# A change to a kernel

A Trainium2 kernel in Tile. Each change is traced through the code before it is run; then its result is given, and at the end why.

## The inputs

From the reference program:

~~~python
D_MODEL = 1024
BATCH = 1
SEQ = 256
DEPTH = 2
HEAD_DIM = 64
ATT_HEADS = D_MODEL // HEAD_DIM
ATT_WIDTH = ATT_HEADS * HEAD_DIM
ROT_DIM = HEAD_DIM // 4
ROPE_THETA = 500000.0
DILATED_PATTERNS = ((128, 1), (512, 4), (2048, 16))
MAX_REACH = 2048
Q_BLOCK = 128
SSM_WIDTH = D_MODEL // 2
SSM_GROUP = 16
SSM_GROUPS = SSM_WIDTH // SSM_GROUP
SSM_STATE = 64
POOL_WIDTH = 2 * D_MODEL
POOL_WINDOWS = (2, 4, 8, 16)
POOL_GROUP = POOL_WIDTH // len(POOL_WINDOWS)
EVEN_IN = 4 * ATT_WIDTH + 2 * SSM_WIDTH
EVEN_OUT = ATT_WIDTH + SSM_WIDTH
ODD_IN = 2 * POOL_WIDTH
N_EVEN = (DEPTH + 1) // 2
N_ODD = DEPTH // 2
RMS_EPS = 1e-6
RET_HEAD_DIM = 128
RET_WIDTH = D_MODEL // 2
RET_HEADS = RET_WIDTH // RET_HEAD_DIM
HGRN_HEAD_DIM = 128
HGRN_WIDTH = D_MODEL - RET_WIDTH
HGRN_HEADS = HGRN_WIDTH // HGRN_HEAD_DIM
MIX_WIDTH = RET_WIDTH + HGRN_WIDTH
IN_WIDTHS = [RET_WIDTH] * 4 + [HGRN_WIDTH] * 5
IN_COLS = sum(IN_WIDTHS)
RET_CHUNK = 128
HGRN_CHUNK = 64
ROPE_BASE = 10000.0
def setup_inputs(seed=0):
    out = dict(first_inputs(seed))
    for name, value in second_inputs(seed + 1).items():
        if name != "x":
            out[name + "_2"] = value
    return out
def setup_inputs(seed=0):
    import zlib
    import numpy as np
    out = dict(_drawn_inputs(seed))
    spreads = {}
    factors = {'ssm_a_re': 8.0,
     'ssm_glu_b': 5.917,
     'norm1_g_2': 2.822,
     'ret_norm_g_2': 6.363,
     'hgrn_norm_g_2': 6.573,
     'lower_bounds_2': 8.0,
     'norm2_g_2': 4.292,
     'final_norm_g_2': 2.832}
    for name, (base, spread) in spreads.items():
        noise = np.random.default_rng([zlib.crc32(name.encode()), seed]).standard_normal(out[name].shape)
        drawn = base * np.exp(spread * noise) if base else spread * noise
        out[name] = __import__('jax').numpy.asarray(drawn.astype(out[name].dtype))
    for name, factor in factors.items():
        out[name] = (out[name] * factor).astype(out[name].dtype)
    return out
~~~

## The kernel

This version passes the check below. Parts that the changes do not touch are left out, as marked.

~~~python
import math
from contextlib import ExitStack
import numpy as np
import concourse.bass as bass
import concourse.tile as tile
from concourse import mybir
from concourse._compat import with_exitstack
F32 = mybir.dt.float32
F32R = mybir.dt.float32r
BF16 = mybir.dt.bfloat16
I32 = mybir.dt.int32
U8 = mybir.dt.uint8
AF = mybir.ActivationFunctionType
OP = mybir.AluOpType
MAGIC = 12582912.0
EPS = 1e-6
D = 1024
T = 256
LEVELS = (1, 2, 4, 8, 16, 32, 64)
class Space:
    def __init__(self, *sizes):
        self.sizes = sizes
        self.log = []
        self.plan = None
        self.hook = None
        self.at = 0
    def event(self, *e):
        self.log.append(e)
    def take(self, n, region):
        k = self.at
        self.at += 1
        self.event("take", k, n, region)
        return k, (self.plan[0][k] if self.plan else 0)
    def give(self, k):
        self.event("give", k)
        if self.hook:
            self.hook()
    def place(self, order=(), size_of=None):
# ... lines 39 to 56 left out
        for r, size in enumerate(self.sizes):
            live, boxes = [], [(-1, -1, 0, 0)] + (gaps if r else [])
            for k, (t, n, reg) in take.items():
                if reg != r:
                    continue
                live = [x for x in live if x[2] > t]
                at = 0
                for a, b, _ in sorted(live):
                    if a - at >= n:
                        break
                    at = max(at, b)
                assert at + n <= size, ("no space", r, at + n)
                live.append((at, at + n, end.get(k, last)))
                addr[k] = at
                boxes.append((t, end.get(k, last), at, at + n))
            B.append(np.array(boxes, dtype=np.int64))
        waddr, when = {}, {}
        nxt = 0
        def room(r, n, t, d, grid):
            size = self.sizes[r]
            busy = sorted((x[2], x[3]) for x in B[r][(B[r][:, 0] < d) & (B[r][:, 1] > t)])
            spots = [size - n] + [a - n for a, _ in reversed(busy)]
            if grid:
                spots = list(range(size - n, -1, -BLOCK)) + (spots if grid == 1 else [])
            for a in spots:
                if 0 <= a <= size - n and not any(x < a + n and a < y for x, y in busy):
                    return a
            return None
        for t in range(last):
            while nxt < len(order):
                w = order[nxt]
                n, d = size_of(w), done[w]
                for r in range(len(self.sizes)):
                    spot = room(r, n, t, d, GRID.get(w[0], 0))
                    if spot is not None:
                        break
                else:
                    assert used[w] > t, ("weight does not fit", w)
                    break
                waddr[w] = (r, spot)
                when.setdefault(t, []).append(w)
                B[r] = np.vstack([B[r], [[t, d, spot, spot + n]]])
                nxt += 1
        return addr, waddr, when
class Buf:
    def __init__(self, space, region, ap, shape, dt):
        self.space, self.base = space, ap
        self.n = int(np.prod(shape))
        self.k, self.a = space.take(self.n, region)
        self.set(shape, dt)
    def set(self, shape, dt):
        self.ap = view(self.base[:, self.a:self.a + self.n], shape, dt)
    def __getitem__(self, k):
        return self.ap[k]
    def free(self):
        self.space.give(self.k)
def view(ap, shape, dt):
    if dt is not F32 and dt is not F32R:
        ap = ap.bitcast(dt)
    if len(shape) > 1:
        names = "abcdefg"[:len(shape)]
        ap = ap.rearrange("p (%s) -> p %s" % (" ".join(names), " ".join(names)),
                          **{k: s for k, s in zip(names[1:], shape[1:])})
    return ap
TUNE = dict(ssm=0.8, h0=0.55, h1=1.0, pr=0, pl=0, hg=2.0, rs=0.3, ro=1.0, pre=3)
KM = 2
BLOCK = 2048
GRID = dict(w_gate_2=2, w_up_2=2, w_down_2=2, w_out_2=2, even_w_in=1, even_w_out=1, odd_w_in=1, odd_w_out=1, w_in_2=1)
SLAB = 31 * 1024
RSLAB = 14 * 1024 + 512
@with_exitstack
def tile_net(ctx, tc, A, out, phases, space, rspace):
    nc = tc.nc
    const = ctx.enter_context(tc.tile_pool(name="const", bufs=1))
    rpool = ctx.enter_context(tc.tile_pool(name="rpool", bufs=1))
    small = ctx.enter_context(tc.tile_pool(name="small", bufs=4))
    psum = ctx.enter_context(tc.tile_pool(name="psum", bufs=4, space=bass.MemoryType.PSUM))
    slab = const.tile([128, SLAB], F32, name="slab")
    second = [None, 0]
    ring = []
    def second_is(dt):
        if dt is F32R and second[1] is not dt:
            second[:] = [rpool.tile([128, RSLAB], F32R, tag="second", name="rslab"), dt]
            ring[:] = [[Buf(rspace, 0, second[0], [512], F32R) for _ in range(4)] for _ in range(2)]
        elif dt is F32:
            for b in sum(ring, []):
                b.free()
            second[:] = [rpool.tile([128, RSLAB], F32, tag="second", name="mslab"), dt]
            space.event("open")
            pump()
    def act(shape, dt=F32):
        if dt is F32R:
            return Buf(rspace, 0, second[0], shape, dt)
        if second[1] is F32:
            return Buf(space, 1, second[0], shape, dt)
        return Buf(space, 0, slab, shape, dt)
    def mm():
        return psum.tile([128, 512], F32, tag="mm", name="mm", bufs=4)
    def ax():
        return psum.tile([128, 512], F32, tag="ax", name="ax", bufs=4)
    held = []
    def work(shape, dt=F32):
        b = act(shape, dt)
        held.append(b)
        return b.ap
    W = {}
    def w_src(item):
        name, idx, lay, r0, r1, c0, c1 = item
        a = A[name]
        if lay == "pack":
            return a
        for k in idx:
            a = a[k]
        if lay == "pk":
            return a.rearrange("(p k) f -> p k f", p=128)[:, r0:r1, c0:c1]
        if lay == "kp":
            return a.rearrange("(k p) f -> p k f", p=128)[:, r0:r1, c0:c1]
        return a.rearrange("g (k p) f -> p g k f", p=128)[:, r0:r1]
    def pump():
        if space.plan is None:
            return
        _, waddr, when = space.plan
        for t in sorted(when):
            if t >= len(space.log):
                break
            for item in when.pop(t):
                src = w_src(item)
                shape = list(src.shape[1:])
                n = int(np.prod(shape))
                r, a = waddr[item]
                W[item] = view((second[0] if r else slab)[:, a:a + n], shape, F32)
                nc.sync.dma_start(W[item], src)
    space.hook = pump
    def weight(item):
        space.event("use", item)
        if space.plan is None:
            src = w_src(item)
            shape = list(src.shape[1:])
            return view(slab[:, 0:int(np.prod(shape))], shape, F32)
        pump()
        return W[item]
    def done(item):
        space.event("done", item)
        pump()
    def pack(name, w=None):
        w = weight(pack_item(name)) if w is None else w
        r, at = {}, 0
        for nm, shape in PACKS[name][0]:
            n = int(np.prod(shape))
            r[nm] = view(w[:, at:at + n], list(shape), F32)
            at += n
        return r
    bg = []
    def strand(g, rate):
        bg.append([g, rate, 0.0])
    def tick():
        for b in list(bg):
            b[2] += b[1]
            while b[2] >= 1.0:
                b[2] -= 1.0
                try:
                    next(b[0])
                except StopIteration:
                    bg.remove(b)
                    break
    def drain(*gs):
        while bg:
            tick()
        for g in gs:
            for _ in g:
                pass
    cnt = [0]
    pre = []
    def presplit(ph):
        if ph not in phases:
            return
        item = FIRST[ph]
        w = weight(halves(item)[0])
        for j in range(TUNE["pre"]):
            pre.append(split_(w[:, j, :]))
    def split(w):
        if pre:
            return pre.pop(0)
        if TUNE["pr"]:
            with tc.high_priority(TUNE["pr"]):
                return split_(w)
        return split_(w)
    def split_(w):
        n = w.shape[-1]
        hi, lo = (r[cnt[0] % 4].ap for r in ring)
        nc.scalar.activation(hi, w, AF.Copy)
        cnt[0] += 1
        e = nc.gpsimd if TUNE["pl"] and cnt[0] % TUNE["pl"] == 0 else nc.vector
        e.tensor_tensor(lo, w, hi, op=OP.subtract)
        return hi, lo
    def proj_tok(w, ks, xs, ps, first, last):
        for j, k in enumerate(ks):
            hi, lo = split(w[:, j, :])
            for i in range(2):
                s = slice(i * 128, i * 128 + 128)
                st, sp = first and j == 0, last and j == len(ks) - 1
                nc.tensor.matmul(ps[i], lhsT=xs[0][:, k, s], rhs=hi, start=st, stop=False)
                nc.tensor.matmul(ps[i], lhsT=xs[1][:, k, s], rhs=hi, start=False, stop=False)
                nc.tensor.matmul(ps[i], lhsT=xs[0][:, k, s], rhs=lo, start=False, stop=sp)
            tick()
    def proj_T(w, ks, xs, ps, first=True, last=True):
        for j, k in enumerate(ks):
            hi, lo = split(w[:, j, :])
            for c in range(4):
                o = ps[c // 2].rearrange("p (a t) -> p a t", a=2)[:, c % 2, :]
                s = slice(c * 128, c * 128 + 128)
                st = first and j == 0 and c % 2 == 0
                sp = last and j == len(ks) - 1
                nc.tensor.matmul(o, lhsT=hi[:, s], rhs=xs[0][:, k, :], start=st, stop=False, skip_group_check=True)
                nc.tensor.matmul(o, lhsT=hi[:, s], rhs=xs[1][:, k, :], start=False, stop=False, skip_group_check=True)
                nc.tensor.matmul(o, lhsT=lo[:, s], rhs=xs[0][:, k, :], start=False, stop=sp, skip_group_check=True)
            tick()
    def halves(item):
        name, idx, lay, r0, r1, c0, c1 = item
        m = (r0 + r1) // 2
        return [(name, idx, lay, r0, m, c0, c1), (name, idx, lay, m, r1, c0, c1)]
    def dense_tok(item, xs):
        ps = [mm(), mm()]
        for n, h in enumerate(halves(item)):
            proj_tok(weight(h), range(h[3], h[4]), xs, ps, n == 0, n == 1)
            done(h)
        return ps
    def dense_T(item, xs, ps):
        for n, h in enumerate(halves(item)):
            proj_T(weight(h), range(h[3], h[4]), xs, ps, n == 0, n == 1)
            done(h)
        return ps
    def dense_rows(item, xs, k0, ps, first, last):
        two = halves(item)
        w = [weight(h) for h in two]
        def part(n, j, hf):
            proj_tok(w[n][:, j:j + 1, hf * 512:hf * 512 + 512], [k0 + 2 * n + j], xs, [ps[0][hf], ps[1][hf]],
                     first and n == 0 and j == 0, last and n == 1 and j == 1)
        if last:
            for m in range(8):
                part(m // 2 % 2, m % 2, m // 4)
            for h in two:
                done(h)
        else:
            for m in range(8):
                part(m // 4, m // 2 % 2, m % 2)
                if m % 4 == 3:
                    done(two[m // 4])
    def sink(n):
        return small.tile([128, n], BF16, tag="sink", name="sink", bufs=1)
    def rstd_from(ss, n, width):
        v = small.tile([128, n], F32, tag=f"rv{n}", name="rv")
        nc.vector.tensor_scalar(v, ss, 1.0 / width, EPS, op0=OP.mult, op1=OP.add)
        r = small.tile([128, n], F32, tag=f"rr{n}", name="rr")
        nc.gpsimd.tensor_tensor(r, v, mhalf[:, 0:1].to_broadcast([128, n]), op=OP.pow)
        return r
    stats = []
    def rstd_of(ss):
        v = small.tile([128, 2], F32, tag="rv2", name="rv")
        nc.vector.scalar_tensor_tensor(v, ss[:, 0:2], EPS, ss[:, 2:4], op0=OP.add, op1=OP.add)
        r = small.tile([128, 2], F32, tag="rr2", name="rr")
        nc.gpsimd.tensor_tensor(r, v, mhalf[:, 0:1].to_broadcast([128, 2]), op=OP.pow)
        return r
    def square(acc, d, dve=False):
        if dve:
            nc.vector.scalar_tensor_tensor(sink(512), d, 1.0 / D, d, op0=OP.mult, op1=OP.mult, accum_out=acc)
        else:
            nc.scalar.activation(sink(512), d, AF.Square, scale=1.0 / 32, accum_out=acc)
    def x_piece(i, h, dve=False):
        if not stats:
            stats.append(small.tile([128, 4], F32, tag="xss", name="xss"))
        square(stats[0][:, 2 * h + i:2 * h + i + 1], xr[:, i, 512 * h:512 * h + 512], dve)
    def x_stats():
        if not stats:
            for h in range(2):
                for i in range(2):
                    x_piece(i, h, i == 1)
        return rstd_of(stats.pop())
    def x_add(i, h, y):
        s = slice(512 * h, 512 * h + 512)
        nc.vector.tensor_tensor(xr[:, i, s], xr[:, i, s], y, op=OP.add)
        x_piece(i, h)
    def diag(r):
        dg = [small.tile([128, 128], F32, tag="diag", name="diag", bufs=2) for _ in range(2)]
        for i in range(2):
            nc.vector.tensor_scalar(dg[i], ident, r[:, i:i + 1], None, op0=OP.mult)
        return dg
    def turned(gain, dg):
        hi = act([8, 256], F32R)
        lo = act([8, 256], F32R)
        for g in range(4):
            p = ax().rearrange("p (a t) -> p a t", a=2)
            for a in range(2):
                k = 2 * g + a
                for i in range(2):
                    nc.tensor.matmul(p[:, a, i * 128:i * 128 + 128], lhsT=xr[:, i, 128 * k:128 * k + 128], rhs=dg[i],
                                     start=True, stop=True, skip_group_check=True)
            for a in range(2):
                k = 2 * g + a
                nc.scalar.activation(hi[:, k, :], p[:, a, :], AF.Copy, scale=gain[:, k:k + 1])
                nc.vector.scalar_tensor_tensor(lo[:, k, :], p[:, a, :], gain[:, k:k + 1], hi[:, k, :],
                                               op0=OP.mult, op1=OP.subtract)
        return hi, lo
    def norm_T(gain):
        return turned(gain, diag(x_stats()))
    def raw_T(gain):
        xs = turned(gain, (ident, ident))
        return xs, x_stats()
    def silu2(outp, ps, shape):
        b = act([512])
        t = b.ap
        tv = t if len(shape) == 1 else t.rearrange("p (a b) -> p a b", a=shape[0])
        nc.scalar.activation(tv, ps, AF.Tanh, scale=0.5)
        nc.vector.scalar_tensor_tensor(outp, tv, 1.0, ps, op0=OP.add, op1=OP.mult)
        b.free()
    def post_add(ps, row):
        ss = small.tile([128, 4], F32, tag="yss", name="yss")
        t = work([4, 512])
        for h in range(2):
            for i in range(2):
# ... lines 377 to 381 left out
        for h in range(2):
            for i in range(2):
                s = slice(512 * h, 512 * h + 512)
                nc.vector.scalar_tensor_tensor(xr[:, i, s], t[:, 2 * h + i], r[:, i:i + 1], xr[:, i, s],
                                               op0=OP.mult, op1=OP.add)
                x_piece(i, h)
    xr = const.tile([128, 2, D], F32, name="xr")
    nc.sync.dma_start(xr, A["x"][0].rearrange("(i p) d -> p i d", p=128))
    ident = const.tile([128, 128], F32, name="ident")
    nc.gpsimd.dma_start(ident, A["ident"])
    gtile = const.tile([128, PACKS["pG"][1]], F32, name="gtile")
    gains = pack("pG", gtile)
    ones = const.tile([128, 128], F32, name="ones")
    nc.gpsimd.memset(ones, 1.0)
    mhalf = const.tile([128, 1], F32, name="mhalf")
    nc.vector.memset(mhalf, -0.5)
    def phase_A():
        V, G, S = nc.vector, nc.gpsimd, nc.scalar
# ... lines 400 to 405 left out
        def s16():
            return work([16])
        def vexp(x):
            y, n, r, u, o = s16(), s16(), s16(), s16(), s16()
# ... lines 410 to 424 left out
        V.tensor_tensor(th, aim, dt, op=OP.mult)
        V.tensor_scalar(n, th, 1.0 / (2 * math.pi), MAGIC, op0=OP.mult, op1=OP.add)
        V.tensor_scalar(n, n, MAGIC, None, op0=OP.subtract)
# ... lines 428 to 433 left out
        phi, ph, pl = s16(), s16(), s16()
# ... lines 435 to 437 left out
        V.tensor_scalar(ph, phi, big, big, op0=OP.add, op1=OP.subtract)
        V.tensor_tensor(pl, phi, ph, op=OP.subtract)
        V.tensor_tensor(t0, are, dt, op=OP.mult)
        rho = vexp(t0)
        def sincos(so, co, f, tmp):
            S.activation(so, f, AF.Sin, scale=6.2831845)
            S.activation(tmp, f, AF.Abs)
            S.activation(co, tmp, AF.Sin, scale=-6.2831845, bias=hpi[:, 0:1])
        hpi = work([1])
        V.memset(hpi, math.pi / 2)
        def chunk(col):
            return ("even_w_in", (0,), "kp", 0, 8, col, col + 512)
# ... lines 450 to 456 left out
            def table1(ct):
                f0, f1 = act([4, 256]), act([4, 256])
                for jj in range(4):
                    S.activation(f0[:, jj], trow, AF.Copy, scale=ph[:, 4 * ct + jj:4 * ct + jj + 1])
                V.tensor_scalar(f1.ap, f0.ap, MAGIC, MAGIC, op0=OP.add, op1=OP.subtract)
                f0v, f1v = (x.ap.rearrange("p a t -> p (a t)") for x in (f0, f1))
                G.tensor_tensor(f0v, f0v, f1v, op=OP.subtract)
                G.tensor_tensor(f1.ap, trow[:, None, :].to_broadcast([128, 4, 256]),
                                pl[:, 4 * ct:4 * ct + 4, None].to_broadcast([128, 4, 256]), op=OP.mult)
                G.tensor_tensor(f0v, f0v, f1v, op=OP.add)
                tab[ct] = (f0, f1)
            def table2(ct):
                f0, f1 = tab[ct]
                f0v, f1v = (x.ap.rearrange("p a t -> p (a t)") for x in (f0, f1))
                V.tensor_scalar(f1.ap, f0.ap, MAGIC, MAGIC, op0=OP.add, op1=OP.subtract)
                G.tensor_tensor(f0v, f0v, f1v, op=OP.subtract)
            def table3(ct):
                f0, f1 = tab[ct]
                sn, cs = act([4, 256]), act([4, 256])
                sincos(sn.ap, cs.ap, f0.ap, f1.ap)
                f0.free()
                f1.free()
                bp = act([2, 4, 128])
                for m, b in enumerate((b_re, b_im)):
                    G.tensor_tensor(bp[:, m].rearrange("p j (h n) -> p (j h) n", h=2),
                                    b[:, ct, :][:, None, :].to_broadcast([128, 8, 64]),
                                    bmask[:, :, None].to_broadcast([128, 8, 64]), op=OP.mult)
                tab[ct] = (sn, cs, bp)
            def rot(ct, jj):
                sn, cs, _ = tab[ct]
                return (x[:, jj][:, None, :].to_broadcast([128, 2, 256]) for x in (cs, sn))
            def enter(ct, jj):
                pb = ax().rearrange("p (a t) -> p a t", a=2)
                for m in range(2):
                    nc.tensor.matmul(pb[:, m, :], lhsT=tab[ct][2][:, m, jj], rhs=uT[:, ct, :], start=True, stop=True,
                                     skip_group_check=True)
                cb, sb = rot(ct, jj)
                ra, rb = act([2, 256]), act([2, 256])
                V.tensor_tensor(ra.ap, pb, cb, op=OP.mult)
                V.tensor_tensor(rb.ap, pb, sb, op=OP.mult)
                G.tensor_tensor(ra[:, 0], ra[:, 0], rb[:, 1], op=OP.add)
                G.tensor_tensor(ra[:, 1], ra[:, 1], rb[:, 0], op=OP.subtract)
                pend[ct, jj] = (ra, rb)
# ... lines 500 to 619 left out
        def qk_chunk(c, isq, dst):
            col = (0 if isq else 1024) + 512 * c
            ps = dense_tok(chunk(col), xs)
            for i in range(2):
# ... lines 624 to 629 left out
                t = [small.tile([128, 8, 8], F32, tag=f"rp{m}", name=f"rp{m}", bufs=2) for m in range(4)]
# ... lines 631 to 641 left out
        def v_chunk(c, dst):
            col = 2048 + 512 * c
            ps = dense_tok(chunk(col), xs)
            for i in range(2):
                S.activation(dst[:, i], ps[i], AF.Copy, scale=0.5)
        def gT_chunk(col, dst):
            ps = dense_T(chunk(col), xs, [mm(), mm()])
            for a in range(2):
                silu2(dst[:, 2 * a:2 * a + 2, :], ps[a].rearrange("p (a t) -> p a t", a=2), [2])
        def heads(qT, kT, vt, sgT, mo):
            nb = k2["nbias"]
            sc, tr = {}, {}
            def scores(ct, hh):
# ... lines 655 to 657 left out
                st = small.tile([128, 6], F32, tag="hst", name="hst")
# ... lines 659 to 674 left out
            def turn(ct, hh):
                pt = ax()
                s = sc.pop((ct, hh))
                for m in range(3):
                    nc.tensor.transpose(pt[:, 128 * m:128 * m + 128], s[:, 128 * m:128 * m + 128], ident)
                s.free()
                s = act([384])
                S.activation(s.ap, pt[:, 0:384], AF.Copy)
                tr[ct, hh] = s
# ... lines 684 to 712 left out
        def group(c, rest):
            qT, kT = act([4, 256]), act([4, 256])
            qk_chunk(c, True, qT)
            qk_chunk(c, False, kT)
            vt = act([2, 512])
            v_chunk(c, vt)
            sgT = act([4, 256])
            gT_chunk(3072 + 512 * c, sgT)
            mo = (act([4, 256], F32R), act([4, 256], F32R))
            return heads(qT, kT, vt, sgT, mo), mo
# ... lines 723 to 745 left out
    def phase_B():
        V = nc.vector
# ... lines 748 to 753 left out
        def axs():
            return [ax(), ax()]
# ... lines 756 to 774 left out
        def out_mm(g, z):
            item = ("odd_w_out", (0,), "kp", 4 * g, 4 * g + 4, 0, 1024)
            dense_rows(item, z, 0, yp, g == 0, g == 3)
            z[0].free()
            z[1].free()
# ... lines 780 to 822 left out
    def phase_C(L):
        V, G = nc.vector, nc.gpsimd
# ... lines 825 to 829 left out
        rh = small.tile([128, 2], F32, tag="rh", name="rh")
        V.tensor_scalar(rh, rx, 0.5, None, op0=OP.mult)
        rhv = small.tile([128, 2], F32, tag="rhv", name="rhv")
# ... lines 833 to 846 left out
        def chunk(n):
            return ("w_in_2", (L,), "kp", 0, 8, 512 * n, 512 * n + 512)
        def tok(n):
            return dense_tok(chunk(n), xs)
        lfh, lfl, kTT = [], [], []
        for d, n in enumerate((5, 6)):
# ... lines 853 to 856 left out
            for i in range(2):
                nc.scalar.activation(kk[:, i], ps[i], AF.Tanh, scale=rh[:, i:i + 1])
                if L == 0:
                    nc.scalar.activation(e[:, i], ps[i], AF.Abs, scale=rx[:, i:i + 1])
                    V.tensor_scalar(z[:, i], ps[i], rx[:, i:i + 1], 0.0, op0=OP.mult, op1=OP.min)
                else:
                    V.tensor_scalar(e[:, i], ps[i], rx[:, i:i + 1], -44.0, op0=OP.mult, op1=OP.max)
            nc.scalar.activation(e.ap, e.ap, AF.Exp, scale=-1.0)
# ... lines 865 to 868 left out
            V.tensor_tensor(z.ap, z.ap, e.ap, op=OP.subtract)
            nc.scalar.activation(lh.ap, z.ap, AF.Copy)
            V.tensor_tensor(ll.ap, z.ap, lh.ap, op=OP.subtract)
            V.tensor_scalar(kk.ap, kk.ap, -0.5, 0.5, op0=OP.mult, op1=OP.add)
            if L:
                V.tensor_tensor(kk.ap, kk.ap, lb[:, None, :].to_broadcast([128, 2, 512]), op=OP.mult)
            for i in range(2):
                p = ax().rearrange("p (c t) -> p c t", c=4)
                for m in range(4):
                    nc.tensor.transpose(p[:, m, :], kk[:, i, m * 128:m * 128 + 128], ident)
                nc.scalar.activation(kt[:, :, i * 128:i * 128 + 128], p, AF.Copy)
            z.free()
            kk.free()
# ... lines 882 to 888 left out
        qTT = act([4, 256])
        ps = dense_T(chunk(4), xs, [mm(), mm()])
        pr = ax()
        dg = diag(rx)
        for i in range(2):
            nc.tensor.matmul(pr[:, 128 * i:128 * i + 128], lhsT=ones, rhs=dg[i], start=True, stop=True,
                             skip_group_check=True)
        rrow = act([256])
        nc.scalar.activation(rrow.ap, pr[:, 0:256], AF.Copy)
        for a in range(2):
            q = act([2, 256])
# ... lines 900 to 909 left out
        PT = [act([4, 256]) for _ in range(2)]
# ... lines 911 to 914 left out
        def hgrn():
            for i in range(2):
                zs = []
                for hp in range(2):
                    E = []
                    for m in range(4):
                        e = act([2, 512])
                        for hh in range(2):
                            h = 2 * hp + hh
                            lh, ll = (lfh[0], lfl[0]) if m < 2 else (lfh[1], lfl[1])
                            p = ax()
                            s = slice(h * 128, h * 128 + 128)
                            nc.tensor.matmul(p, lhsT=lh[:, i, s], rhs=mf[:, m, 64 * i:64 * i + 512], start=True, stop=False)
                            nc.tensor.matmul(p, lhsT=ll[:, i, s], rhs=mf[:, m, 64 * i:64 * i + 512], start=False, stop=True)
# ... lines 929 to 931 left out
                    zk, zq = act([2, 7, 128]), act([2, 7, 128])
                    hs = slice(2 * hp, 2 * hp + 2)
                    ts = slice(i * 128, i * 128 + 128)
                    for m, (src, dst, half) in enumerate(((kTT[0], zk, 0), (qTT, zq, 1), (kTT[1], zk, 1), (qTT, zq, 0))):
                        for l, B in enumerate(LEVELS):
# ... lines 937 to 940 left out
                        yield
                    zf, zb = (zk128, zq128) if i == 0 else (zq128, zk128)
                    sf, sb = (kTT[0], qTT) if i == 0 else (qTT, kTT[1])
                    for m in range(2):
                        tq = slice(i * 128 + 64 * m, i * 128 + 64 * m + 64)
                        G.tensor_tensor(zf[:, hs, tq], E[m][:, :, 448 * i:448 * i + 64], sf[:, hs, tq], op=OP.mult)
                        G.tensor_tensor(zb[:, hs, tq], E[2 + m][:, :, 448 * i:448 * i + 64], sb[:, hs, tq], op=OP.mult)
# ... lines 948 to 954 left out
                    for hh in range(2):
                        nc.tensor.matmul(p[:, 128 * hh:128 * hh + 128], lhsT=kd[:, hh], rhs=qTT[:, 2 * hp + hh, ts],
                                         start=True, stop=True, skip_group_check=True)
                    dst = PT[i][:, hs, ts]
                    nc.scalar.activation(dst, p[:, 0:256].rearrange("p (h t) -> p h t", h=2), AF.Copy)
                    kd.free()
                    for l in range(7):
                        p = ax()
                        for hh in range(2):
                            nc.tensor.matmul(p[:, 128 * hh:128 * hh + 128], lhsT=zk[:, hh, l], rhs=zq[:, hh, l],
                                             start=True, stop=True, skip_group_check=True)
                        V.copy_predicated(dst, mk.bitcast(I32)[:, l, :][:, None, :].to_broadcast([128, 2, 128]),
                                          p[:, 0:256].rearrange("p (h t) -> p h t", h=2))
# ... lines 968 to 974 left out
            for j in range(2):
                p = ax()
                for h in range(4):
                    o = 1 - j
                    nc.tensor.matmul(p[:, 128 * h:128 * h + 128], lhsT=zk128[:, h, j * 128:j * 128 + 128],
                                     rhs=zq128[:, h, o * 128:o * 128 + 128], start=True, stop=True,
                                     skip_group_check=True)
                nc.scalar.activation(PT[j][:, :, o * 128:o * 128 + 128], p.rearrange("p (h t) -> p h t", h=4), AF.Copy)
            yield
        def hgrn_out():
            for i in range(2):
                p = ax()
                for h in range(4):
                    s = slice(h * 128, h * 128 + 128)
                    for j in range(2):
                        nc.tensor.matmul(p[:, s], lhsT=PT[j][:, h, i * 128:i * 128 + 128], rhs=hv[:, j, s],
                                         start=(j == 0), stop=(j == 1), skip_group_check=True)
                ss = small.tile([128, 1], F32, tag="hss", name="hss")
                nc.scalar.activation(sink(512), p, AF.Square, accum_out=ss)
# ... lines 994 to 1000 left out
        def to_mix(a, i, c0, g):
# ... lines 1002 to 1004 left out
            p = ax().rearrange("p (c t) -> p c t", c=4)
            ts = slice(i * 128, i * 128 + 128)
            for m in range(4):
                nc.tensor.transpose(p[:, m, :], a[:, m * 128:m * 128 + 128], ident)
            b = act([4, 128])
            V.scalar_tensor_tensor(b.ap, p, 0.5, g[:, :, None].to_broadcast([128, 4, 128]), op0=OP.mult, op1=OP.mult)
            nc.scalar.activation(mxh[:, c0:c0 + 4, ts], b.ap, AF.Copy)
            V.tensor_tensor(mxl[:, c0:c0 + 4, ts], b.ap, mxh[:, c0:c0 + 4, ts], op=OP.subtract)
            b.free()
        def silu_tok(n, dst):
            ps = tok(n)
            for i in range(2):
                t = act([512])
                nc.scalar.activation(t.ap, ps[i], AF.Tanh, scale=rh[:, i:i + 1])
                V.scalar_tensor_tensor(dst[:, i], t.ap, 1.0, ps[i], op0=OP.add, op1=OP.mult)
                t.free()
        strand(hgrn(), TUNE["hg"])
        pvs = tok(7)
        for i in range(2):
            nc.scalar.activation(hv[:, i], pvs[i], AF.Copy, scale=rhv[:, i:i + 1])
        def rope(n):
            ps = tok(n)
            xT = act([4, 256])
            for i in range(2):
                a, b = act([512]), act([512])
                t, t2 = act([4, 64]), act([4, 64])
                nc.scalar.activation(a.ap, ps[i], AF.Copy, scale=rx[:, i:i + 1])
                av = a.ap.rearrange("p (h c d) -> p h c d", c=2, d=64)
                bv = b.ap.rearrange("p (h c d) -> p h c d", c=2, d=64)
# ... lines 1034 to 1042 left out
                for m in range(4):
                    nc.tensor.transpose(p[:, m, :], b[:, m * 128:m * 128 + 128], ident)
                nc.scalar.activation(xT[:, :, i * 128:i * 128 + 128], p, AF.Copy)
                for x in (t, t2, a, b):
                    x.free()
# ... lines 1048 to 1052 left out
        RP = []
        dec = pack(f"pD{L}")["decay"]
        def ret_scores():
            RP.extend(act([4, 256]) for _ in range(2))
            for h in range(4):
                p = ax().rearrange("p (j t) -> p j t", j=2)
                for j in range(2):
                    nc.tensor.matmul(p[:, j, :], lhsT=rT[1][:, h, j * 128:j * 128 + 128], rhs=rT[0][:, h, :],
                                     start=True, stop=True, skip_group_check=True)
                for j in range(2):
                    V.tensor_tensor(RP[j][:, h, :], p[:, j, :], dec[:, h, j, :], op=OP.mult)
# ... lines 1064 to 1067 left out
        def ret_out():
            for i in range(2):
                p = ax()
                for h in range(4):
                    s = slice(h * 128, h * 128 + 128)
                    for j in range(2):
                        nc.tensor.matmul(p[:, s], lhsT=RP[j][:, h, i * 128:i * 128 + 128], rhs=rv[:, j, s],
                                         start=(j == 0), stop=(j == 1), skip_group_check=True)
                ss = small.tile([128, 4], F32, tag="ss4", name="ss4")
                a = act([4, 128])
# ... lines 1078 to 1094 left out
        for i in range(2):
            nc.scalar.activation(rv[:, i], ps[i], AF.Copy, scale=rx[:, i:i + 1])
        strand(ret_out(), TUNE["ro"])
        silu_tok(8, sgh)
        xs[0].free()
        xs[1].free()
        drain(hgrn_out())
        for b in PT + RP + [hv, zk128, zq128, sgh, sgr, rv]:
            b.free()
        pump()
        ps = [[mm(), mm()], [mm(), mm()]]
        for k in range(2):
            item = ("w_out_2", (L,), "kp", 4 * k, 4 * k + 4, 0, 1024)
            dense_rows(item, mix, 4 * k, ps, k == 0, k == 1)
        mix[0].free()
        mix[1].free()
        for h in range(2):
            for i in range(2):
                x_add(i, h, ps[i][h])
    def phase_M(L):
        V, G = nc.vector, nc.gpsimd
        second_is(F32)
        gain, wr = gains[f"norm2_g{L}"], gains[f"w_router{L}"]
        i32, tri = gains["iota32"], gains["tri"]
        V.tensor_tensor(wr, wr, gains[f"norm2_r{L}"][:, :, None].to_broadcast([128, 8, 32]), op=OP.mult)
        xT = act([8, 256])
        pl = ax()
        def logits(k):
            c = slice(32 * (k % 4), 32 * (k % 4) + 32)
            nc.tensor.matmul(pl[c, 0:256], lhsT=wr[:, k, :], rhs=xT[:, k, :], start=(k < 4), stop=(k > 3),
                             skip_group_check=True)
        for g in range(4):
            p = mm().rearrange("p (a t) -> p a t", a=2)
            for a in range(2):
                for i in range(2):
                    k = 2 * g + a
                    nc.tensor.transpose(p[:, a, i * 128:i * 128 + 128], xr[:, i, 128 * k:128 * k + 128], ident)
            if g < 3:
                nc.scalar.activation(xT[:, 2 * g:2 * g + 2, :], p, AF.Copy)
            else:
                V.tensor_copy(xT[:, 2 * g:2 * g + 2, :], p)
            if g == 2:
                for k in range(4):
                    logits(k)
        for k in range(4, 8):
            logits(k)
        r = x_stats()
        xT.free()
        lg = work([256])
        V.tensor_copy(lg, pl[:, 0:256])
        pt = ax()
        for i in range(2):
            nc.tensor.matmul(pt[:, 16 * i:16 * i + 16], lhsT=lg[:, 128 * i:128 * i + 128], rhs=gains["join"],
                             start=True, stop=True, skip_group_check=True)
        ptv = pt[:, 0:32].rearrange("p (i e) -> p i e", i=2)
        mx = small.tile([128, 2], F32, tag="mx", name="mx")
        V.tensor_reduce(mx, ptv, axis=mybir.AxisListType.X, op=OP.max)
        V.scalar_tensor_tensor(mx, mx, -1.0, r, op0=OP.mult, op1=OP.mult)
        af = small.tile([128, 2, 16], F32, tag="af", name="af", bufs=1)
        sm = small.tile([128, 2], F32, tag="sm", name="sm")
        for i in range(2):
            nc.scalar.activation(af[:, i], ptv[:, i], AF.Exp, scale=r[:, i:i + 1], bias=mx[:, i:i + 1],
                                 accum_out=sm[:, i:i + 1])
        V.reciprocal(sm, sm)
        V.tensor_tensor(af, af, sm[:, :, None].to_broadcast([128, 2, 16]), op=OP.mult)
        pa = ax()
        for i in range(2):
            nc.tensor.transpose(pa[0:16, 128 * i:128 * i + 128], af[:, i], ident)
        at = work([256])[0:16]
        V.tensor_copy(at, pa[0:16, 0:256])
        wk = work([256])[0:16]
        src = at
        for k in range(4):
            m8 = small.tile([16, 8], F32, tag="m8", name="m8")
            V.max(out=m8, in_=src)
            V.match_replace(out=wk, in_to_replace=m8, in_values=src, imm_value=-1.0)
            src = wk
        pp = ax()
        for i in range(2):
            nc.tensor.transpose(pp[:, 16 * i:16 * i + 16], wk[:, 128 * i:128 * i + 128], ident[0:16, 0:16])
        sel = small.tile([128, 2, 16], F32, tag="sel", name="sel", bufs=1)
        V.tensor_scalar(sel, pp[:, 0:32].rearrange("p (i e) -> p i e", i=2), 0.0, None, op0=OP.is_lt)
        pc = ax()
        nc.tensor.matmul(pc[:, 0:32], lhsT=tri, rhs=sel.rearrange("p i e -> p (i e)"), start=True, stop=False,
                         skip_group_check=True)
        nc.tensor.matmul(pc[:, 16:32], lhsT=ones, rhs=sel[:, 0], start=False, stop=True, skip_group_check=True)
        pos = small.tile([128, 2, 16], F32, tag="pos", name="pos", bufs=1)
        V.tensor_tensor(pos, pc[:, 0:32].rearrange("p (i e) -> p i e", i=2), sel, op=OP.mult)
        xe = act([8, 512])
        def gather(gr, e0, e1, ks):
            n, m = 32 * (e1 - e0), len(ks)
            p = ax()
            for j, k in enumerate(ks):
                for i in range(2):
                    nc.tensor.matmul(p[:, n * j:n * j + n], lhsT=xr[:, i, k::8], rhs=gr[:, i, :],
                                     start=(i == 0), stop=(i == 1), skip_group_check=True)
            d = xe[:, ks[0]:ks[0] + m, 32 * e0:32 * e1]
            if m == 1 and ks[0] % 2:
                nc.scalar.activation(d[:, 0], p[:, 0:n], AF.Copy, scale=gain[:, ks[0]:ks[0] + 1])
            else:
                V.tensor_tensor(d, p[:, 0:n * m].rearrange("p (k c) -> p k c", k=m),
                                gain[:, ks[0]:ks[0] + m, None].to_broadcast([128, m, n]), op=OP.mult)
        g0 = act([2, 4, 32])
        V.tensor_tensor(g0.ap, pos[:, :, 0:4, None].to_broadcast([128, 2, 4, 32]),
                        i32[:, None, None, :].to_broadcast([128, 2, 4, 32]), op=OP.is_equal)
        V.tensor_tensor(g0.ap, g0.ap, r[:, :, None, None].to_broadcast([128, 2, 4, 32]), op=OP.mult)
        g0v = g0.ap.rearrange("p i e c -> p i (e c)")
        gather(g0v, 0, 4, range(0, 2))
        gather(g0v, 0, 4, range(2, 4))
        ohs = act([2, 16, 32])
        gr = act([2, 16, 32])
        af5 = small.tile([128, 2, 16], F32, tag="af5", name="af5", bufs=1)
        V.tensor_scalar(af5, af, 0.5, None, op0=OP.mult)
        for i in range(2):
            V.tensor_tensor(ohs[:, i], pos[:, i, :, None].to_broadcast([128, 16, 32]),
                            i32[:, None, :].to_broadcast([128, 16, 32]), op=OP.is_equal)
            G.tensor_tensor(gr[:, i], ohs[:, i], r[:, i:i + 1, None].to_broadcast([128, 16, 32]), op=OP.mult)
            G.tensor_tensor(ohs[:, i], ohs[:, i], af5[:, i, :, None].to_broadcast([128, 16, 32]), op=OP.mult)
        grv = gr.ap.rearrange("p i e c -> p i (e c)")
        yb = act([1024])
        G.memset(yb.ap, 0.0)
        y = None
        for e in range(16):
            es = slice(32 * e, 32 * e + 32)
            pgu = []
            for nm in ("w_gate_2", "w_up_2"):
                p = ax()
                for k0 in range(0, 8, KM):
                    if e == 0 and nm == "w_gate_2" and k0 < 4:
                        gather(g0v, 0, 4, range(k0 + 4, k0 + 6))
                    item = (nm, (L, e), "pk", k0, k0 + KM, 0, 1024)
                    w = weight(item)
                    for k in range(KM):
                        for c in range(4):
                            kk = k0 + k
                            nc.tensor.matmul(p[32 * c:32 * c + 32, 0:256], lhsT=xe[:, kk, es],
                                             rhs=w[:, k, 256 * c:256 * c + 256], start=(kk == 0), stop=(kk == 7),
                                             skip_group_check=True)
                    done(item)
                pgu.append(p)
            if e == 0:
                g0.free()
            if e == 2:
                for k in range(8):
                    gather(grv[:, :, 128:512], 4, 16, [k])
                gr.free()
            t, h = act([256]), act([256])
            nc.scalar.activation(t.ap, pgu[0][:, 0:256], AF.Tanh, scale=0.5)
            V.scalar_tensor_tensor(t.ap, t.ap, 1.0, pgu[0][:, 0:256], op0=OP.add, op1=OP.mult)
            V.tensor_tensor(h.ap, t.ap, pgu[1][:, 0:256], op=OP.mult)
            p = ax()
            for a in range(2):
                nc.tensor.transpose(p[:, 128 * a:128 * a + 128], h[:, 128 * a:128 * a + 128], ident)
            hT = act([2, 128])
            V.tensor_copy(hT.ap, p[:, 0:256].rearrange("p (a t) -> p a t", a=2))
            t.free()
            h.free()
            p = ax()
            for k0 in range(0, 8, KM):
                item = ("w_down_2", (L, e), "kp", k0, k0 + KM, 0, 1024)
                w = weight(item)
                for k in range(KM):
                    kf = k0 + k
                    cc, a = kf // 2, kf % 2
                    for c in range(4):
                        nc.tensor.matmul(p[32 * c:32 * c + 32, 0:256], lhsT=hT[:, a, 32 * cc:32 * cc + 32],
                                         rhs=w[:, k, 256 * c:256 * c + 256], start=(kf == 0), stop=(kf == 7),
                                         skip_group_check=True)
                done(item)
            hT.free()
            b = yb
            for c in range(4):
                q = slice(32 * c, 32 * c + 32)
                if c % 2:
                    nc.scalar.activation(b[q, 256 * c:256 * c + 256], p[q, 0:256], AF.Copy)
                else:
                    V.tensor_copy(b[q, 256 * c:256 * c + 256], p[q, 0:256])
            p = ax()
            for i in range(2):
                for c in range(4):
                    nc.tensor.matmul(p[32 * c:32 * c + 32, 128 * i:128 * i + 128], lhsT=ohs[:, i, e, :], rhs=ident,
                                     start=True, stop=True, skip_group_check=True)
            sT = act([256])
            nc.scalar.activation(sT.ap, p[:, 0:256], AF.Copy)
            if y is None:
                y = [[mm(), mm()], [mm(), mm()]]
            for i in range(2):
                for hf in range(2):
                    nc.tensor.matmul(y[i][hf], lhsT=sT[:, 128 * i:128 * i + 128], rhs=b[:, 512 * hf:512 * hf + 512],
                                     start=(e == 0), stop=(e == 15))
            sT.free()
        for hf in range(2):
            for i in range(2):
                x_add(i, hf, y[i][hf])
        for b in [yb, xe, ohs] + held:
            b.free()
        held[:] = []
        space.event("close")
    for ph in phases:
        pump()
        if ph == ("B" if "B" in phases else phases[0]):
            nc.scalar.dma_start(gtile, A["pG"])
        for b in held:
            b.free()
        held[:] = []
        if ph[0] in "ABC":
            second_is(F32R)
        if ph == "A":
            phase_A()
        elif ph == "B":
            phase_B()
        elif ph[0] == "C":
            phase_C(int(ph[1]))
        elif ph[0] == "M":
            phase_M(int(ph[1]))
        elif ph == "F":
            frow = pack("pF")["final_norm_g"]
            r = x_stats()
            for i in range(2):
                nc.vector.scalar_tensor_tensor(xr[:, i], xr[:, i], r[:, i:i + 1], frow, op0=OP.mult, op1=OP.mult)
                nc.sync.dma_start(out[0, i * 128:i * 128 + 128, :], xr[:, i])
            done(pack_item("pF"))
    if phases[-1] != "F":
        nc.sync.dma_start(out[0].rearrange("(i p) d -> p i d", p=128), xr)
def pack_item(name):
    return (name, (), "pack", 0, 0, 0, 0)
def _packs():
    p = {}
    p["pA"] = [("pre_norm0", (8,)), ("ssm_a_re", (16,)), ("ssm_a_im", (16,)), ("ssm_log_dt", (16,)), ("trow", (256,)),
               ("ssm_b_re", (4, 64)), ("ssm_b_im", (4, 64)), ("ssm_c_re", (16, 16)), ("ssm_c_im", (16, 16)),
               ("bmask", (8,)), ("ssm_d", (4,)), ("ssm_glu_b", (4,)), ("ropc", (2, 8)), ("rops", (2, 8))]
    p["pA2"] = [("nbias", (384,)), ("post_norm0", (1024,))]
    p["pB"] = [("pre_norm1", (8,)), ("pool_scale", (16,)), ("icnt", (4, 16)), ("post_norm1", (1024,))]
    for L in range(2):
        p[f"pE{L}"] = [("hmat", (4, 576))] + ([("lower0", (512,)), ("lower1", (512,))] if L else [])
        p[f"pH{L}"] = [("hmask", (7, 128))]
        p[f"pR{L}"] = [("rotc", (2, 64)), ("rots", (2, 64))]
        p[f"pD{L}"] = [("decay", (4, 2, 256))]
    p["pG"] = [("iota32", (32,)), ("tri", (128,)), ("join", (16,))]
    for L in range(2):
        p["pG"] += [(f"norm1_g{L}", (8,)), (f"ret_norm_g{L}", (4,)), (f"hgrn_norm_g{L}", (4,)),
                    (f"norm2_g{L}", (8,)), (f"norm2_r{L}", (8,)), (f"w_router{L}", (8, 32))]
    p["pF"] = [("final_norm_g", (1024,))]
    return {k: (v, sum(int(np.prod(s)) for _, s in v)) for k, v in p.items()}
PACKS = _packs()
# ... lines 1340 to 1370 left out
def _split_items(p):
    for ph in "ABC":
        for k in [k for k in p if k[0] == ph]:
            r = []
            for w in p[k]:
                name, idx, lay, r0, r1, c0, c1 = w
                if lay in ("pk", "kp") and name != "ssm_glu_w":
                    m = (r0 + r1) // 2
                    r += [(name, idx, lay, r0, m, c0, c1), (name, idx, lay, m, r1, c0, c1)]
                else:
                    r.append(w)
            p[k] = r
    return p
PLAN = _split_items(_plan())
FIRST = {"B": ("odd_w_in", (0,), "kp", 0, 8, 0, 512)}
FIRST.update({f"C{L}": ("w_in_2", (L,), "kp", 0, 8, 2560, 3072) for L in range(2)})
PHASES = ("A", "B", "C0", "M0", "C1", "M1", "F")
def w_floats(item):
    name, idx, lay, r0, r1, c0, c1 = item
    if lay == "pack":
        return PACKS[name][1]
    return (r1 - r0) * (2048 if lay == "g" else c1 - c0)
def build(nc, aps, out, phases):
    import concourse.bacc as bacc
    space = Space(SLAB, RSLAB)
    nc0 = bacc.Bacc("TRN2", target_bir_lowering=False, num_devices=1)
    aps0 = {k: nc0.dram_tensor(a.tensor.name, a.shape, F32, kind="ExternalInput").ap() for k, a in aps.items()}
    out0 = nc0.dram_tensor("out0", out.shape, F32, kind="ExternalOutput").ap()
    tc0 = tile.TileContext(nc0)
    tc0.__enter__()
    rspace = Space(RSLAB)
    tile_net(tc0, aps0, out0, phases, space, rspace)
    order = [w for ph in phases for w in PLAN[ph]]
    real, rreal = Space(SLAB, RSLAB), Space(RSLAB)
    real.plan = space.place(order, w_floats)
    rreal.plan = rspace.place()
    with tile.TileContext(nc) as tc:
        tile_net(tc, aps, out, phases, real, rreal)
def _constants():
# ... lines 1410 to 1418 left out
    def tiles(a):
        return np.ascontiguousarray(a.reshape(2, 128, -1).transpose(1, 0, 2))
# ... lines 1421 to 1441 left out
    for l, B in enumerate(LEVELS):
# ... lines 1443 to 1445 left out
        mid2 = (second // B) * B
        cs = slice(64 * l + 64, 64 * l + 128)
        hm[0, :, cs] = (r > first[None]) & (r < mid1[None])
        hm[1, :, cs] = (r >= mid2[None]) & (r <= second[None])
        hm[2, :, cs] = (r >= mid2[None]) & (r < second[None])
        hm[3, :, cs] = (r >= first[None]) & (r < mid1[None])
        same = (s[:, None] // (2 * B)) == (s[None, :] // (2 * B))
# ... lines 1453 to 1462 left out
def joined(a, name):
    return np.concatenate([a[k].reshape(128, -1) for k, _ in PACKS[name][0]], axis=1)
def _layout(inputs):
    a = {k: np.ascontiguousarray(v) for k, v in inputs.items()}
    def states(v):
        return np.ascontiguousarray(v[0].reshape(16, 2, 64).transpose(1, 2, 0).reshape(128, 16))
# ... lines 1469 to 1475 left out
    def every(v):
        return np.broadcast_to(v.reshape(1, -1), (128, v.size))
# ... lines 1478 to 1501 left out
def kernel(**inputs):
# ... lines 1503 to 1507 left out
    for name, a in arrays.items():
        feed[f"in_{name}_dram"] = a
        aps[name] = nc.dram_tensor(f"in_{name}_dram", a.shape, mybir.dt.from_np(a.dtype), kind="ExternalInput").ap()
    out = nc.dram_tensor("out_0_dram", (1, T, D), F32, kind="ExternalOutput").ap()
# ... lines 1512 to 1515 left out
~~~

## The check

Each version is built for the chip and then run in the instruction-level simulator with its race detector on. The run must end, and the outputs must be finite and agree with the reference within bounds. A version can fail by a data race, a semaphore race, a deadlock, NaN or inf, wrong values, a read of memory that it has not written, or a refusal by the build. The simulator fills memory that was never written with NaN and refuses most reads of bytes that still belong to an earlier tile. Tile gives a tile its slot at its first write; tiles of one tag take their slots in the order in which the code first writes them, while other ready work may be reordered; a deadlock over slots is found when the kernel is built. The race detector takes semaphore waits and drains, with what follows from them, as order. Queue order serves between TensorE's matmuls and transposes, except in the row-tile case below; on another engine it does not order a compute instruction's write after an earlier compute instruction's read, whatever the distance. It also counts as data races, when nothing orders them, two engines on one PSUM bank and 32-partition quadrant, reads included; two matmuls from different row tiles of one tiling mode into one bank and quadrant; and two Pool instructions in which different Q7 cores both read or both write the same 16 partitions, the cores being counted from each operand's start partition. A wait on an engine's compute instruction covers its earlier compute instructions. Most reads of SBUF or PSUM bytes last written under another tensor's name are refused, padding included.

## Change 1, to the kernel above

~~~diff
--- before.py
+++ after.py
@@ -122,8 +122,8 @@
 KM = 2
 BLOCK = 2048
 GRID = dict(w_gate_2=2, w_up_2=2, w_down_2=2, w_out_2=2, even_w_in=1, even_w_out=1, odd_w_in=1, odd_w_out=1, w_in_2=1)
-SLAB = 31 * 1024
-RSLAB = 14 * 1024 + 512
+SLAB = 32 * 1024 + 256
+RSLAB = 15 * 1024
 @with_exitstack
 def tile_net(ctx, tc, A, out, phases, space, rspace):
     nc = tc.nc
@@ -1140,12 +1140,13 @@
             logits(k)
         r = x_stats()
         xT.free()
-        lg = work([256])
-        V.tensor_copy(lg, pl[:, 0:256])
+        lg = act([256])
+        V.tensor_copy(lg.ap, pl[:, 0:256])
         pt = ax()
         for i in range(2):
             nc.tensor.matmul(pt[:, 16 * i:16 * i + 16], lhsT=lg[:, 128 * i:128 * i + 128], rhs=gains["join"],
                              start=True, stop=True, skip_group_check=True)
+        lg.free()
         ptv = pt[:, 0:32].rearrange("p (i e) -> p i e", i=2)
         mx = small.tile([128, 2], F32, tag="mx", name="mx")
         V.tensor_reduce(mx, ptv, axis=mybir.AxisListType.X, op=OP.max)
@@ -1160,9 +1161,9 @@
         pa = ax()
         for i in range(2):
             nc.tensor.transpose(pa[0:16, 128 * i:128 * i + 128], af[:, i], ident)
-        at = work([256])[0:16]
+        bufs = [act([256]) for _ in range(2)]
+        at, wk = (b[0:16] for b in bufs)
         V.tensor_copy(at, pa[0:16, 0:256])
-        wk = work([256])[0:16]
         src = at
         for k in range(4):
             m8 = small.tile([16, 8], F32, tag="m8", name="m8")
@@ -1172,6 +1173,8 @@
         pp = ax()
         for i in range(2):
             nc.tensor.transpose(pp[:, 16 * i:16 * i + 16], wk[:, 128 * i:128 * i + 128], ident[0:16, 0:16])
+        for b in bufs:
+            b.free()
         sel = small.tile([128, 2, 16], F32, tag="sel", name="sel", bufs=1)
         V.tensor_scalar(sel, pp[:, 0:32].rearrange("p (i e) -> p i e", i=2), 0.0, None, op0=OP.is_lt)
         pc = ax()
@@ -1211,8 +1214,6 @@
             G.tensor_tensor(gr[:, i], ohs[:, i], r[:, i:i + 1, None].to_broadcast([128, 16, 32]), op=OP.mult)
             G.tensor_tensor(ohs[:, i], ohs[:, i], af5[:, i, :, None].to_broadcast([128, 16, 32]), op=OP.mult)
         grv = gr.ap.rearrange("p i e c -> p i (e c)")
-        yb = act([1024])
-        G.memset(yb.ap, 0.0)
         y = None
         for e in range(16):
             es = slice(32 * e, 32 * e + 32)
@@ -1262,13 +1263,8 @@
                                          skip_group_check=True)
                 done(item)
             hT.free()
-            b = yb
-            for c in range(4):
-                q = slice(32 * c, 32 * c + 32)
-                if c % 2:
-                    nc.scalar.activation(b[q, 256 * c:256 * c + 256], p[q, 0:256], AF.Copy)
-                else:
-                    V.tensor_copy(b[q, 256 * c:256 * c + 256], p[q, 0:256])
+            yv = act([256])
+            V.tensor_copy(yv.ap, p[:, 0:256])
             p = ax()
             for i in range(2):
                 for c in range(4):
@@ -1278,17 +1274,20 @@
             nc.scalar.activation(sT.ap, p[:, 0:256], AF.Copy)
             if y is None:
                 y = [[mm(), mm()], [mm(), mm()]]
-            for i in range(2):
-                for hf in range(2):
-                    nc.tensor.matmul(y[i][hf], lhsT=sT[:, 128 * i:128 * i + 128], rhs=b[:, 512 * hf:512 * hf + 512],
-                                     start=(e == 0), stop=(e == 15))
+            for hf in range(2):
+                for i in range(2):
+                    for a in range(2):
+                        q = slice(64 * hf + 32 * a, 64 * hf + 32 * a + 32)
+                        nc.tensor.matmul(y[i][hf][:, 256 * a:256 * a + 256], lhsT=sT[q, 128 * i:128 * i + 128],
+                                         rhs=yv[q, :], start=(e == 0 and a == 0), stop=(e == 15),
+                                         skip_group_check=True)
+            yv.free()
             sT.free()
         for hf in range(2):
             for i in range(2):
                 x_add(i, hf, y[i][hf])
-        for b in [yb, xe, ohs] + held:
+        for b in [xe, ohs]:
             b.free()
-        held[:] = []
         space.event("close")
     for ph in phases:
         pump()
~~~

### Trace

1. The hunks in order.
   - SLAB goes from 31744 to 33024 floats, and RSLAB from 14848 to 15360 floats.
   - `lg` becomes an `act` buffer, freed after the two join matmuls.
   - `at` and `wk` come from two `act([256])` buffers, freed after the `pp` transposes.
   - The `yb` buffer and its memset are removed.
   - The four quadrant copies into `yb` become one `V.tensor_copy(yv.ap, p[:, 0:256])`.
   - The four 128-row combine matmuls become eight 32-row ones, over `hf`, `i`, `a`. They write column halves of the `mm` banks `y[i][hf]` from partitions `q` of `sT` and `yv`.
   - The final free list drops `yb` and `held`.

2. Space. SLAB takes 33024*4 = 132096 bytes and the second slab 15360*4 = 61440, together 193536.
   - In `const`, `xr` takes 8192, `ident` 512, `ones` 512 and `mhalf` 4, or 32 padded. `gtile` holds 176 + 2*288 = 752 floats, 3008 bytes. The running total is 205792.
   - In `small`, `sink` takes 1024, `diag` 2*512 = 1024, and the four `rp` tags 4*2*256 = 2048. The total is 209888.
   - The visible little tags, padded to 32 bytes and with four buffers, are: `rv2`, `rr2`, `rh`, `rhv`, `mx`, `sm`, `xss`, `yss`, `ss4`, `hss`, `hst` and `m8`, 128 bytes each, so 1536. `af`, `sel`, `pos` and `af5` add 512. One- and four-wide `rv` and `rr` variants would add about 512. The total is 212448.
   - The Trainium skill (SBUF) gives about 208 KiB usable. The visible sum fits with about 400 bytes to spare. Tags in left-out lines could alter it, so the sum shows no refusal but is tight.

3. `lg`. The writer is `V.tensor_copy(lg.ap, pl[:, 0:256])`, and the readers are the two join matmuls through `lg[:, ...]`, which `Buf.__getitem__` supports. `lg.free()` only gives the range back to `Space`. Later users write the same Tile tensor, `second[0]`, so Tile's access history orders them behind the matmul reads. This closes.

4. `at` and `wk`. The generator gives `b[0:16]`, a 16-partition access pattern over 256 columns. `at` is filled before `V.max`. `wk` is written by the first `match_replace` before it becomes `src` at k=1. The last reader is the pair of `pp` transposes, traced before the frees. The shapes equal the old ones. This closes.

5. `held`. Are any held buffers lost by removing `+ held` from the end of `phase_M`? The phase loop runs `for b in held: b.free()` and clears the list before each phase. The three removed `work` calls were the only ones printed in `phase_M`, so nothing is left to free there. This closes.

6. `yv`. Each expert's `p` receives matmuls for c = 0..3 at partitions 32c..32c+31, columns 0..255, with kf from 0 to 7. All 128 partitions and 256 columns are written before the copy. The copy reads PSUM on VectorE and writes fp32 to SBUF, which is legal. Removing the memset is sound, since no zero block is now read.

7. Arithmetic of the combine. Group c = 2*hf + a holds output columns 256c..256c+255.
   - hf=0, a=0 uses q = 0..31 and columns 0..255 of `y[i][0]`. With a=1, q = 32..63 and columns 256..511.
   - hf=1, a=0 uses q = 64..95. With a=1, q = 96..127.
   - `sT` has `ohs` for expert e transposed at each quadrant, so quadrant c supplies the same 32 slots by token. The values agree with the old block-diagonal product.

8. Flags. At e=0, `start` is set only for a=0. That clears the bank's bits on all four output quadrants and writes columns 0..255. The a=1 matmul finds columns 256..511 clear and overwrites. At e=7 both halves accumulate, and at e=15 `stop` is set. In program order this is correct, so the flags close if the two instructions really complete one after the other.

9. Do they? Each contraction is 32 rows, starting at partition 0, 32, 64 or 96. The Trainium skill (TensorE) says that the row tile position follows from where the operands start in SBUF, and that such matmuls in distinct row groups run concurrently. The first pair at e=0, i=0, hf=0 is:
   - row tile 0, reading `sT[0:32, 0:128]` and `yv[0:32]`, writing `y[0][0][:, 0:256]`;
   - row tile 32, reading `sT[32:64, 0:128]` and `yv[32:64]`, writing `y[0][0][:, 256:512]`.
   Each output covers 128 partitions, hence all four quadrants. `y[0][0]` is one [128, 512] fp32 tile, exactly one 2 KiB bank. Disjoint columns do not separate them.

10. Is there a wait between them? Both depend on the same two producers, the VectorE copy into `yv` and the ScalarE copy into `sT`. The first matmul already waits for those, and nothing from another engine is traced between a=0 and a=1. Between two TensorE instructions there is only queue order, and the check excepts row tiles from what queue order serves. The Trainium skill (PSUM) records that writes from different row tiles of one tiling mode into one bank and quadrant raise a collision. The tiling mode is the same for both: 32 rows by 128 columns.

11. Could the loop order separate the pair? The innermost loop is `a`, so the two row tiles of a bank are adjacent. At hf=1, tiles 64 and 96 meet in `y[i][1]` in the same way. The middle trip e=7 and the last, e=15, repeat it. The pair is unordered at the first expert of M0.

12. Other row-tiled or column-tiled places. The existing gate, up, down and `sT` matmuls use full 128-row contractions into different column quadrants, so they bring no second row tile. The new reads of `yv` and `sT` are ordered behind their writers, and `yv.free()` is as harmless as `lg.free()`.

13. Weighing. The data flow and flags give the intended numbers in order, and the space is tight but fits on what is printed. The certain fault is the pair of row tiles 0 and 32 in one bank and all its quadrants, met at e=0 on every schedule. A space refusal is only a remote possibility resting on unseen tags. The forecast is a data race on the banks of `y`.

Verdict before the run: it fails with a data race (chance of passing: 4 in 100).

### Result

The version failed with a data race.

~~~text
PsumBankConflict: PSUM bank conflict (core 0): PE WRITE(mm_5549) and the earlier PE WRITE(mm_5549) both use PSUM bank 6, partitions 0-31, and nothing orders them: the earlier instruction is PE instruction #3200 and engine PE is only synchronized with PE instructions through #3196. PSUM collision: two Tensor Engine matmuls from different row tiles (stationary operands at SBUF partitions 0 and 32, tiling mode 32x128) write the same PSUM bank quadrant (partitions 0-127 and 0-127) without ordering. The PE array runs different row tiles of one tiling mode concurrently; on trn2 this is NRT error 1004 (PSUM_COLLISION) at 4 or more fp32 columns per matmul and silently wrong sums at 1-2 columns.
Prior Instruction I-5553 :  PE Matmult wait:S[Activation_49]>=613 out=[dt.float32@mm_5549_set:[[512, 128], [1, 256]]] in=[dt.float32@mslab_5304_set+4096:[[15360, 32], [1, 256]], dt.float32@mslab_5304_set+6400:[[15360, 32], [1, 128]]] start_tensor_calc=True stop_tensor_calc=False tile_size=(32, 128) tile_position=(0, 0) 
Current Instruction I-5554 :  PE Matmult out=[dt.float32@mm_5549_set+256:[[512, 128], [1, 256]]] in=[dt.float32@mslab_5304_set+495616:[[15360, 32], [1, 256]], dt.float32@mslab_5304_set+497920:[[15360, 32], [1, 128]]] start_tensor_calc=False stop_tensor_calc=False tile_size=(32, 128) tile_position=(32, 0) 
~~~

## Trying a fix

Step 9 already names this fault: instructions I-5553 and I-5554, stationary partitions 0 and 32, tiling mode 32x128, both write bank 6 as mm_5549, `y[0][0]`. A repair can give each row tile its own bank, so index `y` by row tile and halve it by `i`.

~~~diff
--- before.py
+++ after.py
@@ -1274,11 +1274,11 @@
             nc.scalar.activation(sT.ap, p[:, 0:256], AF.Copy)
             if y is None:
-                y = [[mm(), mm()], [mm(), mm()]]
+                y = [mm() for _ in range(4)]
             for hf in range(2):
                 for i in range(2):
                     for a in range(2):
                         q = slice(64 * hf + 32 * a, 64 * hf + 32 * a + 32)
-                        nc.tensor.matmul(y[i][hf][:, 256 * a:256 * a + 256], lhsT=sT[q, 128 * i:128 * i + 128],
-                                         rhs=yv[q, :], start=(e == 0 and a == 0), stop=(e == 15),
+                        nc.tensor.matmul(y[2 * hf + a][:, 256 * i:256 * i + 256], lhsT=sT[q, 128 * i:128 * i + 128],
+                                         rhs=yv[q, :], start=(e == 0 and i == 0), stop=(e == 15),
                                          skip_group_check=True)
             yv.free()
@@ -1286,5 +1286,8 @@
         for hf in range(2):
             for i in range(2):
-                x_add(i, hf, y[i][hf])
+                for a in range(2):
+                    s = slice(512 * hf + 256 * a, 512 * hf + 256 * a + 256)
+                    V.tensor_tensor(xr[:, i, s], xr[:, i, s], y[2 * hf + a][:, 256 * i:256 * i + 256], op=OP.add)
+                x_piece(i, hf)
         for b in [xe, ohs]:
             b.free()
~~~

Each of the four `mm` banks now receives only row tile 64*hf + 32*a, for both `i`, so queue order serves its accumulation. At e=0 the `i == 0` matmul clears the bank and `i == 1` overwrites clear columns. The bank count stays four and SBUF is unchanged. The new risk is the indexing of the split residual adds, whose columns 512*hf + 256*a match group c. A fault hidden behind the first remains possible, but the patched forms suggest a pass. Chance of passing: 88 in 100.

The patched version passed the check.

The run confirms the patch cures the fault: in the combine each `y` bank now takes matmuls from one row tile alone, so queue order serves its accumulation, and no wait was added. It does not test the hunks singly, and the patched version was not run on a chip. The patch gives up no part of the change. It costs eight 256-column residual adds in place of four of 512. No other printed place needs mending.

## Why change 1 failed

The deciding rule is that different row tiles of one tiling mode may not write one PSUM bank and quadrant unordered; queue order does not serve there. The check text and the Trainium skill on PSUM state it.

Before the change, `lhsT=sT[:, 128 * i:128 * i + 128]` contracted all 128 rows, so there was a single row tile.

A chip would be harmed: the skill measured error 1004 at 4 or more fp32 columns for such writes, and these have 256 (this kernel was not run on a chip).

The trace in hindsight. Steps 9 and 10 decided it, and both hold: they named the row tiles, the shared bank and the lack of a wait. The sums of step 2 recount, leaving about 400 bytes to spare. They rested partly on left-out tags and an estimate of about 512 bytes for small variants. The result settles that doubt, since the version was built and reached the simulator. Step 8's flag reasoning holds only in program order, as it says. Step 12 did not discuss the 16-row `pp` transposes as row tiles; they are unchanged in form and use one row start. The patched version passed.

To carry over. When a contraction is split over several row tiles, check that every PSUM bank and quadrant receives writes from only one row tile of a tiling mode, or that a wait or an explicit drain orders the writes of different row tiles; disjoint columns and queue order do not suffice.
